# One hybrid transformer block: NSA and SB attention, SSM scan, gated FFN

A Trainium2 kernel in Tile, and a series of changes to it. Each change is traced through the code, then its result is given.

The kernel normalises the input into a resident pair `h_hi` and `h_lo`, and runs its dense products as three float32r matmuls over high and low parts. `nsa_stage`, `sb_stage` and `ssd_stage` write their branch results to DRAM in `y_d`, while `Fill` generators put gate and projection products between their steps and store the gates in `g_d`. `tail_stage` reloads both, mixes the three branches, and runs the output projection and the feed-forward part. Pools sit on a left and a right stack, tags rotate over `bufs` slots, and a slot passes on once every accessor of its old tile is done. All semaphores are derived from tracked reads and writes; `tc.issue_after` adds queue-order edges on one engine.

## The inputs

The reference program's inputs, by name, type and shape:

~~~text
x: float32 [1, 1024, 1024]
pre_mix_norm: float32 [1, 1024]
w_in: float32 [1, 1024, 9000]
ssm_conv_w: float32 [1, 4, 2048]
ssm_conv_b: float32 [1, 2048]
ssm_dt_bias: float32 [1, 16]
ssm_a_log: float32 [1, 16]
ssm_d: float32 [1, 16]
ssm_norm: float32 [1, 1024]
cmp_pos_k: float32 [1, 32, 64]
cmp_w1_k: float32 [1, 2048, 64]
cmp_w2_k: float32 [1, 64, 64]
cmp_pos_v: float32 [1, 32, 64]
cmp_w1_v: float32 [1, 2048, 64]
cmp_w2_v: float32 [1, 64, 64]
w_br_ssm: float32 [1, 1024, 1024]
w_br_sb: float32 [1, 512, 1024]
w_br_nsa: float32 [1, 512, 1024]
w_out: float32 [1, 1024, 1024]
post_mix_norm: float32 [1, 1024]
pre_ffn_norm: float32 [1, 1024]
ffn_w_up: float32 [1, 1024, 5632]
ffn_conv_w: float32 [1, 3, 5632]
ffn_conv_b: float32 [1, 5632]
ffn_w_down: float32 [1, 2816, 1024]
post_ffn_norm: float32 [1, 1024]
~~~

## The kernel

This version passes the check below. Parts that the changes do not touch are left out, as marked.

~~~python
import itertools
from contextlib import ExitStack
import numpy as np
import concourse.bass as bass
import concourse.tile as tile
from concourse import mybir
from concourse._compat import with_exitstack
F32 = mybir.dt.float32
R32 = mybir.dt.float32r
BF = mybir.dt.bfloat16
AF = mybir.ActivationFunctionType
OP = mybir.AluOpType
AX = mybir.AxisListType.X
PSUM = bass.MemoryType.PSUM
DRAM = bass.MemoryType.DRAM
T = 1024
DM = 1024
EPS = 1e-6
NEG = -1e30
NFF = 22
HEADS_G = 4
SB_SCALE = 128.0 ** -0.5
PV_PRE, PV_FFN, PV_SSM, PV_D, PV_CW, PV_CB, PV_FW, PV_FB, PV_PM, PV_PF = np.cumsum(
    [0, 8, 8, 8, 8, 64, 16, 132, 44, 8]).tolist()
PV_N = PV_PF + 8
C_ID, C_TI, C_MD, C_ME, C_TS, C_NT, C_SM = [128 * i for i in range(7)]
C_N = 8 * 128
SWAP = 32, 127
# ... lines 29 to 74 left out
def layout(a):
    def units(w, cols, width=128):
        w = w[:, cols]
        k = w.shape[0] // 128
        u = w.shape[1] // width
        return np.ascontiguousarray(
            w.reshape(k, 128, u, width).transpose(2, 1, 0, 3).reshape(u, 128, k * width))
    def per_channel(v):
        v = v.reshape(-1, v.shape[-1] // 128, 128) if v.ndim > 1 else v.reshape(1, -1, 128)
        return v.transpose(2, 1, 0).reshape(128, -1)
# ... lines 85 to 89 left out
    XB, SB, NQ, NK, NG, MG, DT = 1024, 3088, 4624, 5136, 5904, 5928, 3072
# ... lines 91 to 109 left out
        per_channel(g["pre_mix_norm"]), per_channel(g["pre_ffn_norm"]), per_channel(g["ssm_norm"]),
        per_channel(np.repeat(g["ssm_d"], 64)), per_channel(g["ssm_conv_w"][:, ch]),
        per_channel(g["ssm_conv_b"][ch]), per_channel(g["ffn_conv_w"][:, fch]),
        per_channel(g["ffn_conv_b"][fch]), per_channel(g["post_mix_norm"]),
        per_channel(g["post_ffn_norm"])], axis=1)
    assert pv.shape == (128, PV_N)
    up = g["ffn_w_up"]
    dn = g["ffn_w_down"]
    dns = [units(dn[c * 128:(c + n) * 128], ar(DM)) for c, n in DOWN]
    out.update(
        xT=np.ascontiguousarray(x.T), wfm=wfm, pv=np.ascontiguousarray(pv),
        hv=np.ascontiguousarray(np.stack([g["ssm_dt_bias"], g["ssm_a_log"]])),
        pos=np.ascontiguousarray(np.tile(np.stack([g["cmp_pos_k"], g["cmp_pos_v"]]).transpose(2, 0, 1), (2, 1, 1))
                                 .reshape(128, 64)),
        w1=np.ascontiguousarray(np.stack([g["cmp_w1_k"], g["cmp_w1_v"]]).reshape(2, 16, 2, 64, 64)
                                .transpose(0, 2, 3, 1, 4).reshape(2, 128, 1024)),
        w2=np.ascontiguousarray(np.stack([g["cmp_w2_k"], g["cmp_w2_v"]])),
        wb_ssm=units(g["w_br_ssm"], ar(DM)), wb_sb=units(g["w_br_sb"], ar(DM)),
        wb_nsa=units(g["w_br_nsa"], ar(DM)), wo=units(g["w_out"], ar(DM)),
        wup=units(up, fch), **{f"wdn{i}": d for i, d in enumerate(dns)})
    return out
TM_CHUNKS = [(0, 256), (256, 512), (512, 768), (768, 1064)]
DOWN = [(0, 2), (2, 4), (6, 4), (10, 4), (14, 4), (18, 4)]
LAST = [(0, 512), (512, 768), (768, 1024)]
N_GATES = 12
SB_GATES = (12, 13, 14, 15, 15)
SSD_GATES = (15, 17, 19, 20, 24)
NSA_FILL = (2, 0)
NSA_SLOTS = 9
NSA_LAG = 3
NSA_EARLY = 32
NSA_LEAD = 0
NSA_SWITCH = (10, 1)
SB_FILL = (1.2, 1.2, 1.2, 1.2)
SSD_FILL = 2
SSD_LAST = 5
SSM_ORDER = (0, 1, 4, 2, 5, 3), (2, 3, 0, 1, 4, 5)
W_BUFS = (3, 4, 4)
U_BUFS = 4
OSQ = 2
N_FIRST = 4
SB_SLO = 1
SB_WLO = 0
H_POOL = (0, 1, 3, 5), (1, 3, 5)
SPLIT_AT = 7
NORM_AT = 4
T_POOL = (range(8), (0, 1, 2))
T_AT = 3
@with_exitstack
def trunk(ctx: ExitStack, tc: tile.TileContext, A: dict, outT: bass.AP, dbg=None):
    nc = tc.nc
    act = nc.scalar.activation
    V, P = nc.vector, nc.gpsimd
    in_order = [False]
    def pe(f):
        def g(*a, **k):
            i = f(*a, **k)
            return tc.keep_in_program_order(i) if in_order[0] else i
        return g
    mm, tr = pe(nc.tensor.matmul), pe(nc.tensor.transpose)
    def fl(ap):
        return ap.bitcast(F32)
    cp = ctx.enter_context(tc.tile_pool(name="const", reuse_waits="tile", bufs=1))
    dram = ctx.enter_context(tc.tile_pool(name="scratch", reuse_waits="tile", bufs=1, space=DRAM))
    wp = ctx.enter_context(tc.tile_pool(name="w", reuse_waits="tile", bufs=1))
    TABLE = "natural_log_exp_and_others"
    nc.scalar.preload_act_table_set(TABLE)
    tab = cp.tile([128, C_N], F32, name="tab")
    pv = cp.tile([128, PV_N], F32, name="pv")
    ones = cp.tile([128, 128], F32, name="ones")
    V.memset(ones, 1.0)
    eps = cp.tile([128, 1], F32, name="eps")
# ... lines 182 to 184 left out
    rtab = cp.tile([128, 256], R32, name="rtab")
    neg_tri_r = rtab[:, 128:256]
    sb_mask = tab[:, C_SM:C_SM + 256]
    def rsqrt_mean(r, v, ps, n):
        act(r, ps, AF.Ln, scale=1.0 / n, bias=eps)
        V.tensor_scalar(v, ps, 1.0 / n, EPS, op0=OP.mult, op1=OP.add)
        act(r, r, AF.Exp, scale=-0.5)
        V.tensor_tensor(v, v, r, op=OP.mult)
        V.scalar_tensor_tensor(v, v, -0.5, r, op0=OP.mult, op1=OP.mult)
        V.scalar_tensor_tensor(r, v, 1.5, r, op0=OP.add, op1=OP.mult)
    def sigmoid(dst, src):
        act(dst, src, AF.Exp, scale=-1.0)
        act(dst, dst, AF.Ln, bias=1.0)
        act(dst, dst, AF.Exp, scale=-1.0)
    def pvc(base, i, n=1):
        return pv[:, base + i:base + i + n]
    scr = {}
    def scratch(name, shape):
        scr[name] = dram.tile(shape, F32, name=name, tag=name)
        return scr[name]
# ... lines 205 to 209 left out
    def load_w(src, n, tiles=None, raw=None, eng=None):
        if raw is None:
            raw = wp.tile([128, n], F32, name="wraw", bufs=2)
        nc.sync.dma_start(raw, src)
        hi, lo = tiles or (wp.tile([128, n], R32, name="whi", bufs=2), wp.tile([128, n], R32, name="wlo", bufs=2))
        act(hi, raw, AF.Copy)
        (eng or (V if tiles else P)).tensor_tensor(lo, raw, fl(hi), op=OP.subtract)
        return hi, lo
    def fm_unit(pool, w, rhs, nk, halves=(0, 1), at=None):
        hi, lo = w
        out = []
        for h in halves:
            ps = pool.tile([128, 512], F32, name="dense", tag="dense")
# ... lines 223 to 232 left out
    def half_unit(pool, w, rhs, nk, h, out):
        ps = pool.tile([128, 512], F32, name="dense", tag="dense")
        out.append(ps)
        hi, lo = w
        for k in range(nk):
            s = slice(k * 128, (k + 1) * 128)
            for a, b in ((hi, 0), (hi, 1), (lo, 0)):
                mm(ps, a[:, s], rhs(k, h)[b], start=k == 0 and a is hi and b == 0, stop=k == nk - 1 and a is lo)
            yield
    def hs(h):
        return slice(h * 512, (h + 1) * 512)
    def conv(o, h, ps, taps, bias, halo, by_act=False):
# ... lines 245 to 256 left out
        return end
    st1 = ctx.enter_context(ExitStack())
    hp = st1.enter_context(tc.tile_pool(name="hT", reuse_waits="tile", bufs=1))
    h_hi = hp.tile([128, 8, T], R32, name="h_hi")
    h_lo = hp.tile([128, 8, T], R32, name="h_lo")
    psd = st1.enter_context(tc.tile_pool(name="psd", reuse_waits="tile", bufs=2, space=PSUM))
    psa = st1.enter_context(tc.tile_pool(name="psa", reuse_waits="tile", bufs=1, space=PSUM))
    def h_rhs(k, h):
        s = slice(h * 512, (h + 1) * 512)
        return h_hi[:, k, s], h_lo[:, k, s]
    PS_BUFS = dict(s=2, t=2, o=1, b=1)
    def ps_(tag, dt=F32):
        return psa.tile([128, 512], dt, name="ps_" + tag, tag=tag, bufs=PS_BUFS[tag])
    def ps_s():
        return ps_("s")
    def ps_t():
        return ps_("t")
    def ps_o():
        return ps_("o")
    def ps_b(dt=F32):
        return ps_("b", dt)
    def ps_tb():
        return ps_("t", BF)
    start = ExitStack()
    tmw = start.enter_context(tc.tile_pool(name="tm_w", side="right", reuse_waits="tile", bufs=1))
    n1 = ExitStack()
    n1p = n1.enter_context(tc.tile_pool(name="n1", side="right", reuse_waits="tile", bufs=1))
    def tm_part(ci, p, eng):
        n = 2 * (TM_CHUNKS[ci][1] - TM_CHUNKS[ci][0])
        raw = tmw.tile([128, 592], F32, name="traw", bufs=2)[:, :n]
        nc.sync.dma_start(raw, A[f"wtm{ci}"][p])
        hi = tmw.tile([128, 592], R32, name="thi", bufs=4)[:, :n]
        lo = tmw.tile([128, 592], R32, name="tlo", bufs=4)[:, :n]
        act(hi, raw, AF.Copy)
        eng.tensor_tensor(lo, raw, fl(hi), op=OP.subtract)
        return hi, lo
    def load_tm(ci):
        return [tm_part(ci, p, P) for p in range(4)]
    def tm_products(ps, ci, ws, t, k):
        n = TM_CHUNKS[ci][1] - TM_CHUNKS[ci][0]
        hi, lo = ws[k // 2]
        s = slice((k % 2) * n, (k % 2 + 1) * n)
        ts = slice(t * 128, (t + 1) * 128)
        for m, (a, b) in enumerate(((h_hi, hi), (h_hi, lo), (h_lo, hi))):
            mm(ps[:, :n], a[:, k, ts], b[:, s], start=k == 0 and m == 0, stop=k == 7 and m == 2)
# ... lines 302 to 305 left out
    for h in range(2):
        for k in range(8):
            x = n1p.tile([128, 512], F32, name=f"x{k}", bufs=2)
# ... lines 309 to 314 left out
    def first_half(h, tiles):
        ss = n1p.tile([128, 512], F32, name="ss", bufs=2)
        for k in range(8):
# ... lines 318 to 322 left out
            else:
                sq = n1p.tile([128, 512], F32, name="sq", bufs=2)
# ... lines 325 to 333 left out
    def ps_d():
        return psd.tile([128, 512], F32, name="dense", tag="dense")
    def norm(h, ss):
# ... lines 337 to 339 left out
        rt, v, rq = [n1p.tile([128, 4], F32, name=f"r{n}", bufs=2) for n in "tvq"]
        rsqrt_mean(rt, v, ps[:, 0:4], DM)
        V.tensor_scalar(rq, rt, 0.125, None, op0=OP.mult)
        rb = n1p.tile([128, 4, 128], F32, name="rb")
# ... lines 344 to 348 left out
    def q_out(ci, t, ps, scale):
        q = tmw.tile([128, 256], F32, name="q_out", bufs=2)
        act(q, ps[:, :256], AF.Copy, scale=scale)
        nc.sync.dma_start(q_d[ci, t], q)
    def normalise(h, r):
        for k in range(8):
            x = xs[h][k]
            V.scalar_tensor_tensor(x, x, pvc(PV_PRE, k), r, op0=OP.mult, op1=OP.mult)
            act(h_hi[:, k, hs(h)], x, AF.Copy)
            (P if k % 2 else V).tensor_tensor(h_lo[:, k, hs(h)], x, fl(h_hi[:, k, hs(h)]), op=OP.subtract)
    for h, tiles in ((0, [[ps_s, ps_s, ps_t, ps_t]]), (1, [[ps_o, ps_d], [ps_s, ps_s]])):
# ... lines 360 to 363 left out
        normalise(h, r)
    n1.close()
    U_CMP, U_SB, U_SSM, U_GATE = 0, 2, 14, 38
    def unit_steps(u, evict):
        w = load_w(A["wfm"][u], 1024)
        for h in range(2):
            ps, = fm_unit(psd, w, h_rhs, 8, halves=(h,))
            evict(h, ps)
            yield
    def fine_steps(u, evict):
        w = load_w(A["wfm"][u], 1024)
        for h in range(2):
            out = []
            yield from half_unit(psd, w, h_rhs, 8, h, out)
            evict(h, out[0])
    class Fill:
        def __init__(self, *gens):
            self.g = itertools.chain(*gens)
        def take(self, n):
            for _ in itertools.islice(self.g, n):
                pass
        def rest(self):
            for _ in self.g:
                pass
    gp = st1.enter_context(tc.tile_pool(name="gp", reuse_waits="tile", bufs=2))
    def gates(j0, j1, steps=unit_steps):
        for j in range(j0, j1):
            def evict(h, ps):
                e = gp.tile([128, 512], F32, name="gate_e")
                sigmoid(e, ps)
                nc.sync.dma_start(g_d[j * 128:(j + 1) * 128, hs(h)], e)
            yield from steps(U_GATE + j, evict)
    keep = st1.enter_context(tc.tile_pool(name="keep", reuse_waits="tile", bufs=1))
    dt_t = keep.tile([128, 8, 16], F32, name="dt_t")
    acum = keep.tile([128, 8, 16], F32, name="acum")
    dte = keep.tile([128, 8, 16], F32, name="dte")
    eend = keep.tile([128, 8, 16], F32, name="eend")
    acum_d = dram.tile([128, 128], F32, name="acum_d", tag="acum_d")
    nsa = ExitStack()
    nsa_stage(nc, tc, nsa, locals(), start)
    nsa.close()
    both = ExitStack()
    hd = both.enter_context(tc.tile_pool(name="sb_ssd", side="right", reuse_waits="tile", bufs=2))
    def row_t(n, dt=F32):
        return hd.tile([128, T], dt, name=f"row{n}")
    def silu(dst, src, tmp):
        sigmoid(tmp, src)
        V.tensor_tensor(dst, src, tmp, op=OP.mult)
    def conv4(o, h, ps, taps, bias, edge):
        n = len(taps) - 1
        m = n if h else 0
        act(o[:, m:], ps[:, m:], AF.Identity, bias=bias, scale=taps[0])
        if h == 0:
            act(edge[:, :n], ps[:, 512 - n:], AF.Identity, bias=bias, scale=taps[n])
            for d in range(1, n):
                V.scalar_tensor_tensor(edge[:, :d], ps[:, 512 - d:], taps[d], edge[:, :d], op0=OP.mult, op1=OP.add)
        else:
            V.scalar_tensor_tensor(o[:, :n], ps[:, :n], taps[0], edge[:, :n], op0=OP.mult, op1=OP.add)
        for d in range(1, n + 1):
            V.scalar_tensor_tensor(o[:, d:], ps[:, :512 - d], taps[d], o[:, d:], op0=OP.mult, op1=OP.add)
    def ssm_project(q, res):
        res.extend([None] * 6)
        for u in SSM_ORDER[q > 0]:
            o = res[u] = row_t(u)
            if u < 4:
                cu = q * 4 + u
                halo = hd.tile([128, 4], F32, name="halo")
            def evict(h, ps):
                x = o[:, hs(h)]
                if u < 4:
                    conv4(x, h, ps, [pvc(PV_CW, 4 * cu + 3 - d) for d in range(4)], pvc(PV_CB, cu), halo)
                tmp = hd.tile([128, 512], F32, name="half")
                silu(x, x if u < 4 else ps, tmp)
            yield from (fine_steps if q == 0 else unit_steps)(U_SSM + 6 * q + u, evict)
    ssm = [[] for _ in range(4)]
    sb = ExitStack()
    sb_stage(nc, tc, sb, locals())
    sb.close()
    own = ExitStack()
    yr = own.enter_context(tc.tile_pool(name="nsa_rows", side="right", reuse_waits="tile", bufs=1))
    ssd = ExitStack()
    ssd_stage(nc, tc, ssd, locals())
    ssd.close()
    st1.close()
    st2 = ExitStack()
    tail_stage(nc, tc, st2, locals())
    st2.close()
class L:
    def __init__(self, d):
        self.__dict__.update(d)
def nsa_stage(nc, tc, es, env, start):
    E = L(env)
    A, act, V, P, mm, tr, fl = E.A, E.act, E.V, E.P, E.mm, E.tr, E.fl
    ident, ps_s, ps_t, ps_o, ps_b, ps_tb = E.ident, E.ps_s, E.ps_t, E.ps_o, E.ps_b, E.ps_tb
    kp = es.enter_context(tc.tile_pool(name="nsa_k", reuse_waits="tile", bufs=1))
    V_hi = kp.tile([128, 8, 2, 2, 65], R32, name="V_hi")
    V_lo = kp.tile([128, 8, 2, 2, 65], R32, name="V_lo")
    one = E.ones[:, 0:32].rearrange("p (t a g) -> p t a g", t=8, a=2)
    V.tensor_copy(V_hi[:, :, :, :, 64], one)
    V.tensor_tensor(V_lo[:, :, :, :, 64], one, one, op=OP.subtract)
    sg = kp.tile([128, 8, 24], F32, name="sg")
    KC = [kp.tile([128, 128], F32, name=f"KC{g}") for g in range(2)]
    VC = [kp.tile([128, 128], F32, name=f"VC{g}") for g in range(2)]
    qa = kp.tile([128, 8, 8, 3], F32, name="qa")
    nc.sync.dma_start(qa.rearrange("p a b c -> p (a b c)"), A["c_qa"])
    fa = kp.tile([128, 8, 2, 16], F32, name="fa")
    nc.sync.dma_start(fa.rearrange("p a b c -> p (a b c)"), A["c_fa"])
    some = kp.tile([128, 1], F32, name="some")
    nc.sync.dma_start(some, A["c_some"])
    ident_b = kp.tile([128, 128], BF, name="ident_b")
    V.tensor_copy(ident_b, ident)
    mask_d = kp.tile([128, 128], BF, name="mask_d")
    V.tensor_copy(mask_d, E.tab[:, C_MD:C_MD + 128])
    mask_e = kp.tile([128, 128], BF, name="mask_e")
    V.tensor_copy(mask_e, E.tab[:, C_ME:C_ME + 128])
    early = ExitStack()
    wk = early.enter_context(tc.tile_pool(name="nsa_w", side="right", reuse_waits="tile", bufs=1))
    ks_ = ExitStack()
    kt = ks_.enter_context(tc.tile_pool(name="nsa_kt", side="right", reuse_waits="tile", bufs=1))
    ktm = kt.tile([128, 8, 256], F32, name="ktm")
    dtr = wk.tile([128, 8, 40], F32, name="dtr")
# ... lines 485 to 499 left out
    token_major(1, E.load_tm(1))
    ck_ = ExitStack()
    ck = ck_.enter_context(tc.tile_pool(name="cmp", reuse_waits="tile", bufs=1))
    pos = ck.tile([128, 2, 2, 8, 2], F32, name="pos")
    nc.sync.dma_start(pos.rearrange("p s b l q -> p (s b l q)"), A["pos"])
    half = [slice(0, 64), slice(64, 128)]
    for s in range(2):
        w1 = ck.tile([128, 16, 64], F32, name="w1", bufs=2)
        nc.sync.dma_start(w1.rearrange("p l o -> p (l o)"), A["w1"][s])
        w2 = ck.tile([64, 2, 64], F32, name="w2", bufs=2)
        for d in range(2):
            nc.sync.dma_start(w2[:, d, :], A["w2"][s])
        kk = [ck.tile([128, 8, 128], F32, name=f"kk{b}", bufs=1) for b in range(2)]
        def evict(h, ps):
            for b, g, q in itertools.product(range(2), range(2), range(2)):
                V.tensor_tensor(kk[b][half[q], :, g * 64 + h * 32:g * 64 + (h + 1) * 32],
                                ps[half[g]].rearrange("p (c l q) -> p q l c", l=8, q=2)[:, q],
                                pos[half[g], s, b, :, q, None].to_broadcast([64, 8, 32]), op=OP.add)
# ... lines 518 to 523 left out
        e = ck.tile([128, 64], F32, name="ce", bufs=2)
# ... lines 525 to 528 left out
        ht = ck.tile([64, 2, 2, 64], F32, name="ht", bufs=2)
# ... lines 530 to 539 left out
        for g in range(2):
            dst = (KC if s == 0 else VC)[g]
            P.memset(dst, 0.0)
            for q in half:
                V.tensor_copy(dst[q, q], pk[q, g * 64:(g + 1) * 64])
    ck_.close()
    kg = es.enter_context(tc.tile_pool(name="nsa_kg", reuse_waits="tile", bufs=1))
    K1 = [kg.tile([128, T], R32, name=f"K1_{a}") for a in range(2)]
    K2 = [kg.tile([128, T], R32, name=f"K2_{a}") for a in range(2)]
    kx_ = ExitStack()
    kx = kx_.enter_context(tc.tile_pool(name="nsa_kx", reuse_waits="tile", bufs=1))
    k_d = [E.dram.tile([192, T], F32, name=f"k_d{a}", tag=f"k_d{a}") for a in range(2)]
    for a in range(2):
        augf = kx.tile([128, T], F32, name="augf", bufs=1)
        nc.sync.dma_start(augf[64:128, :], A["c_aug"][a])
        V.tensor_copy(K1[a][64:128, :], augf[64:128, :])
    def keys(g):
        for a in range(2):
            k1, k2 = (K1[a], K2[a]) if g == 0 else (kx.tile([64, T], R32, name="k1"), kx.tile([128, T], R32, name="k2"))
            for c in range(2):
                p = ps_s()
                kd = kt.tile([128, 4, 2, 64], F32, name="kd", bufs=2)
# ... lines 562 to 572 left out
    def next_keys(a, c0, c1):
        nc.sync.dma_start(fl(K1[a][0:64, c0:c1]), k_d[a][0:64, c0:c1])
        nc.sync.dma_start(fl(K2[a][:, c0:c1]), k_d[a][64:192, c0:c1])
    token_major(2, E.load_tm(2))
    keys(0)
    keys(1)
    kx_.close()
    ks_.close()
    token_major(3, E.load_tm(3))
    fill = E.Fill(E.gates(0, N_GATES, E.fine_steps))
    fill.take(NSA_EARLY)
    E.sigmoid(sg, dtr[:, :, 16:40])
    hv = wk.tile([128, 2, 16], F32, name="hv")
    nc.sync.dma_start(hv, bass.AP(tensor=A["hv"].tensor, offset=A["hv"].offset, ap=[[0, 128], [16, 2], [1, 16]]))
    dz = wk.tile([128, 8, 16], F32, name="dz")
    V.tensor_tensor(dz, dtr[:, :, 0:16], hv[:, 0:1, :].to_broadcast([128, 8, 16]), op=OP.add)
    da = wk.tile([128, 8, 16], F32, name="da")
# ... lines 590 to 593 left out
    ea = wk.tile([128, 16], F32, name="ea")
    act(ea, hv[:, 1, :], AF.Exp)
    dta = kp.tile([128, 8, 16], F32, name="dta")
    V.scalar_tensor_tensor(dta, E.dt_t, -1.0, ea[:, None, :].to_broadcast([128, 8, 16]), op0=OP.mult, op1=OP.mult)
    early.close()
    start.close()
    wk = es.enter_context(tc.tile_pool(name="nsa_q", reuse_waits="tile", bufs=2))
    tops = [wk.tile([128, 4, 128], F32, name=f"top{n}", bufs=1) for n in range(2)]
    for t in tops:
        P.memset(t, 0.0)
    def compressed(g, i):
        qs = wk.tile([128, 256], F32, name="q_in", bufs=3)
        nc.sync.dma_start(qs, q_d[g, i])
        qd = wk.tile([128, 4, 2, 64], F32, name="qd", bufs=2)
# ... lines 608 to 612 left out
        qT = wk.tile([128, 2, 128], F32, name="qT", bufs=1)
# ... lines 614 to 618 left out
        bias = wk.tile([128, 256], F32, name="cbias")
        nc.sync.dma_start(bias, A["c_bias"][g * 8 + i])
        p = wk.tile([128, 4, 64], F32, name="cp")
# ... lines 622 to 624 left out
        m4 = wk.tile([128, 8], F32, name="m4")
# ... lines 626 to 633 left out
        aug = wk.tile([128, 4, 32], BF, name="aug", bufs=3)
        P.memset(aug, 0.0)
        P.tensor_copy(aug[:, :, 0:3], qa[:, i, g * 4:(g + 1) * 4, :])
        if i >= 4:
            imp = wk.tile([128, 64], F32, name="imp")
            V.tensor_reduce(imp, p.rearrange("p h n -> p n h"), axis=AX, op=OP.add)
            im = wk.tile([128, 16], F32, name="im")
# ... lines 641 to 645 left out
            top = wk.tile([128, 8], F32, name="top")
            V.max(top, im)
            left = wk.tile([128, 16], F32, name="left")
# ... lines 649 to 656 left out
        pT = wk.tile([128, 2, 128], F32, name="pT", bufs=1)
# ... lines 658 to 662 left out
        y = wk.tile([128, 4, 64], F32, name="yacc", bufs=4)
# ... lines 664 to 666 left out
        Q1 = wk.tile([128, 512], R32, name="Q1", bufs=3)
        Q2 = wk.tile([128, 512], R32, name="Q2", bufs=3)
# ... lines 669 to 681 left out
    def maxima(g, i):
        Q1 = res[g, i][0]
        k0s = (0, max(0, i - 4))
        MM = tops[i % 2]
        mx = wk.tile([128, 4, 2, 2], F32, name="mx") if i >= 4 else None
# ... lines 687 to 715 left out
    def attend():
        run = []
        def score(g, i, a, kb):
# ... lines 719 to 723 left out
            w = wk.tile([128, 4, 128], F32, name="wT", bufs=W_BUFS[0])
# ... lines 725 to 731 left out
            hi = wk.tile([128, 512], R32, name="wT_hi", bufs=W_BUFS[1])
            lo = wk.tile([128, 512], R32, name="wT_lo", bufs=W_BUFS[2])
# ... lines 734 to 737 left out
        def value(w, g, i, a, kb):
# ... lines 739 to 745 left out
            if kb == i:
                oT = wk.tile([128, 512], F32, name="oT", bufs=2)
                act(oT[:65], po[0][:65], AF.Copy)
                later.append((1, lambda: merge(oT, g, i, a)))
        def merge(oT, g, i, a):
# ... lines 751 to 755 left out
            f = wk.tile([128, 4], F32, name="of")
# ... lines 757 to 763 left out
        def finish(g, i, y):
# ... lines 765 to 768 left out
            yT = wk.tile([128, 2, 128], F32, name="yT", bufs=1)
# ... lines 770 to 830 left out
    at = wk.tile([128, 128], F32, name="acum_t", bufs=1)
# ... lines 832 to 836 left out
def sb_stage(nc, tc, es, env):
    E = L(env)
    A, act, V, P, mm, tr, fl = E.A, E.act, E.V, E.P, E.mm, E.tr, E.fl
    ident, ps_s, ps_t, ps_o, ps_b = E.ident, E.ps_s, E.ps_t, E.ps_o, E.ps_b
    hd, row_t = E.hd, E.row_t
    wk = es.enter_context(tc.tile_pool(name="sb_w", reuse_waits="tile", bufs=2))
    def project(h, res):
        q_hi, q_lo, k_hi, k_lo, v_hi, v_lo = [row_t(n, R32) for n in range(6)]
        v_hi, v_lo = [x.rearrange("p (t d) -> p t d", d=128) for x in (v_hi, v_lo)]
        res.extend((q_hi, q_lo, k_hi, k_lo, v_hi, v_lo))
        def ev_q(c, ps):
            s = E.hs(c)
            act(q_hi[:, s], ps, AF.Copy, scale=SB_SCALE)
            V.scalar_tensor_tensor(q_lo[:, s], ps, SB_SCALE, fl(q_hi[:, s]), op0=OP.mult, op1=OP.subtract)
        def ev_k(c, ps):
            s = E.hs(c)
            act(k_hi[:, s], ps, AF.Copy)
            V.tensor_tensor(k_lo[:, s], ps, fl(k_hi[:, s]), op=OP.subtract)
            hi, lo, src = [x.rearrange("p (t k) -> p t k", k=128) for x in (k_hi[:, s], k_lo[:, s], ps)]
            for m, n in (SWAP, SWAP[::-1]):
                act(hi[:, :, m], src[:, :, n], AF.Copy)
                V.tensor_tensor(lo[:, :, m], src[:, :, n], fl(hi[:, :, m]), op=OP.subtract)
        def ev_v(c, ps):
            vT = hd.tile([128, 512], F32, name="half")
# ... lines 861 to 864 left out
            pt = E.psd.tile([128, 512], F32, name="dense", tag="dense")
# ... lines 866 to 873 left out
    def chain(h, c, ps_z, ps_out, q_hi, q_lo, k_hi, k_lo, v_hi, v_lo):
        def tl(nm, dt=F32, bufs=None):
            return wk.tile([128, 512], dt, name=nm, tag=f"{nm}{c}", bufs=bufs)
# ... lines 877 to 879 left out
        def cols(kb):
            j = kb - 4 * c
            return j, min(max(j, 0) * 128, 256), slice(kb * 128, (kb + 1) * 128)
        def strict(x, kb):
            j, c0, _ = cols(kb)
            if j >= 0:
                dg = slice(c0, (j + 1) * 128)
                V.tensor_tensor(x[:, dg], x[:, dg], E.sb_mask[:, 256 - (dg.stop - c0):], op=OP.min)
# ... lines 888 to 934 left out
        y = wk.tile([128, 512], F32, name="ysb", bufs=2)
# ... lines 936 to 958 left out
def ssd_stage(nc, tc, es, env):
    E = L(env)
    A, act, V, P, mm, tr, fl = E.A, E.act, E.V, E.P, E.mm, E.tr, E.fl
    ident, ps_s, ps_t, ps_o, ps_b, pvc = E.ident, E.ps_s, E.ps_t, E.ps_o, E.ps_b, E.pvc
    wk = es.enter_context(tc.tile_pool(name="ssd_w", reuse_waits="tile", bufs=2))
# ... lines 964 to 966 left out
    def cums():
        for q in range(4):
            for c in range(8):
                cum = wk.tile([128, 4, 128], F32, name="cum", bufs=3)
                r0 = c * 16 + 4 * q
                nc.sync.dma_start(cum, E.acum_d[None, r0:r0 + 4, :].to_broadcast([128, 4, 128]))
                coming.append(cum)
                yield
# ... lines 975 to 977 left out
    def scan(q, fill, x0, x1, B, C, z0, z1):
        xs, zs = (x0, x1), (z0, z1)
        state = wk.tile([128, 4, 64], F32, name="state", bufs=1)
        sf = state.rearrange("p h d -> p (h d)")
        hs = slice(4 * q, 4 * q + 4)
        def decays(c):
# ... lines 984 to 986 left out
            dec = wk.tile([128, 4, 128], F32, name="dec")
# ... lines 988 to 992 left out
            if c > 0:
                act(cum, cum, AF.Exp)
                Cd = wk.tile([128, 4, 128], F32, name="Cd")
                P.tensor_tensor(Cd, cum, C[:, None, c * 128:(c + 1) * 128].to_broadcast([128, 4, 128]), op=OP.mult)
            return dec, Cd
        def front(c):
# ... lines 999 to 1006 left out
            cb = wk.tile([128, 128], F32, name="cb")
            V.tensor_tensor(cb, pt[:, 384:512], tri_i, op=OP.mult)
            xdt = wk.tile([128, 4, 64], F32, name="xdt")
            V.tensor_tensor(xdt, xt, E.dt_t[:, c, hs, None].to_broadcast([128, 4, 64]), op=OP.mult)
            W = wk.tile([128, 4, 128], F32, name="W")
            P.tensor_tensor(W, dec, cb[:, None, :].to_broadcast([128, 4, 128]), op=OP.mult)
            Bt = xe = None
            if c < 7:
                Bt = wk.tile([128, 128], F32, name="Bt")
                act(Bt, pt[:, 256:384], AF.Copy)
                xe = wk.tile([128, 4, 64], F32, name="xe")
# ... lines 1018 to 1024 left out
            def heads(lhs, rhs, first, last_):
                for h in range(4):
                    o = po[(h % 2) * 64:(h % 2 + 1) * 64, (h // 2) * 128:(h // 2 + 1) * 128]
                    last[0] = mm(o, lhs[:, h, :], rhs[:, h, :], start=first and h < 2, stop=last_, skip_group_check=True)
# ... lines 1029 to 1041 left out
        for c in range(8):
            new = front(c + 1) if c < 7 else None
            back(*st)
            fill.take(SSD_FILL if q < 3 else c < SSD_LAST)
            st = new
        for n in range(2):
            V.tensor_tensor(xs[n], xs[n], zs[n], op=OP.mult)
            act(zs[n], xs[n], AF.Square)
        P.tensor_tensor(z0, z0, z1, op=OP.add)
        for h in range(2):
            s = slice(h * 512, (h + 1) * 512)
            ps = ps_s()
            mm(ps, E.ones, z0[:, s], start=True, stop=True)
            E.rsqrt_mean(z1[:, s], z0[:, s], ps, 256)
        for n in range(2):
            V.scalar_tensor_tensor(xs[n], xs[n], pvc(PV_SSM, 2 * q + n), z1, op0=OP.mult, op1=OP.mult)
            r0 = (2 * q + n) * 128
            nc.sync.dma_start(E.y_d[r0:r0 + 128, :], xs[n])
    st = E.ssm
    cut = SSD_GATES
    for q in range(4):
        more = [E.ssm_project(q + 1, st[q + 1])] if q < 3 else []
        fill = E.Fill(*more, E.gates(cut[q], cut[q + 1]))
        scan(q, fill, *st[q])
        with tc.issue_after(last[0].ins):
            fill.rest()
def tail_stage(nc, tc, es, env):
    E = L(env)
    A, act, V, P, mm, tr, fl, pvc = E.A, E.act, E.V, E.P, E.mm, E.tr, E.fl, E.pvc
    load_w, fm_unit = E.load_w, E.fm_unit
    psd = es.enter_context(tc.tile_pool(name="psd2", reuse_waits="tile", bufs=5, space=PSUM))
    psn = es.enter_context(tc.tile_pool(name="psn", reuse_waits="tile", bufs=3, space=PSUM))
    mp = es.enter_context(tc.tile_pool(name="mixed", reuse_waits="tile", bufs=1))
    def hi_t(dt=R32):
        return mp.tile([128, 512], dt, name="hi", bufs=16)
    def lo_t(dt=R32):
        return mp.tile([128, 512], dt, name="lo", bufs=16)
    mix, h2 = {}, {}
    hs = E.hs
    br = ExitStack()
    yp = br.enter_context(tc.tile_pool(name="y", reuse_waits="tile", bufs=3))
    bt = br.enter_context(tc.tile_pool(name="br", reuse_waits="tile", bufs=2))
    yq = y2 = None
    def load_y(k):
        n = 3 * (k % 2)
        def kept(m, dt=F32):
            return E.row_t(n + m, dt) if k < 14 else E.yr.tile([128, T], dt, name=f"y{n + m}")
        raw = kept(0) if 12 <= k < 14 else bt.tile([128, T], F32, name="yraw")
        nc.sync.dma_start(raw, E.y_d[k * 128:(k + 1) * 128, :])
        if k >= 12:
            hi, lo = kept(1, R32), kept(2, R32)
        else:
            p = yq if k < 6 else y2 if k in (6, 11) else yp
            hi, lo = p.tile([128, T], R32, name="yhi"), p.tile([128, T], R32, name="ylo")
        act(hi, raw, AF.Copy)
        V.tensor_tensor(lo, raw, fl(hi), op=OP.subtract)
        return hi, lo
    part = {}
    for n, (br_i, k0, nk, src) in enumerate(((2, 12, 4, "wb_nsa"), (1, 8, 4, "wb_sb"), (0, 0, 8, "wb_ssm"))):
        if n == 1:
            y2 = br.enter_context(tc.tile_pool(name="y2", reuse_waits="tile", bufs=2))
        if n == 2:
            yq = br.enter_context(tc.tile_pool(name="yq", side="right", reuse_waits="tile", bufs=6))
        ys = [load_y(k0 + k) for k in range(nk)]
        for j in range(8):
            pss = fm_unit(psd, load_w(A[src][j], nk * 128), lambda k, h: [y[:, hs(h)] for y in ys[k]], nk)
            e = bt.tile([128, T], F32, name="ge")
            nc.sync.dma_start(e, E.g_d[(br_i * 8 + j) * 128:(br_i * 8 + j + 1) * 128, :])
            for h in range(2):
                b = e[:, hs(h)]
                d = b
                if n == 0:
                    d = part[h, j] = lo_t(F32)
                V.tensor_tensor(d, pss[h], b, op=OP.mult)
                if n == 1:
                    P.tensor_tensor(part[h, j], part[h, j], b, op=OP.add)
                elif n == 2:
                    P.tensor_tensor(b, part[h, j], b, op=OP.add)
                    hi, lo = mix[h, j] = hi_t(), lo_t()
                    act(hi, b, AF.Copy)
                    V.tensor_tensor(lo, b, fl(hi), op=OP.subtract)
        if n == 0:
            E.own.close()
            E.both.close()
    br.close()
    op2 = es.enter_context(tc.tile_pool(name="o", reuse_waits="tile", bufs=1))
    def x_t(dt=R32):
        return op2.tile([128, 512], dt, name="x", bufs=26)
    wr_ = ExitStack()
    wr = wr_.enter_context(tc.tile_pool(name="wr", reuse_waits="tile", bufs=1))
    w3_ = ExitStack()
    w3 = w3_.enter_context(tc.tile_pool(name="w3", reuse_waits="tile", bufs=1))
    count = itertools.count()
    def load_w3(src, n):
        tiles = None
        if next(count) % 3 == 2:
            tiles = [w3.tile([128, 1024], R32, name=f"w{x}") for x in ("hi", "lo")]
        return load_w(src, n, tiles, eng=P)
    op = ExitStack()
    ow = op.enter_context(tc.tile_pool(name="ow", reuse_waits="tile", bufs=2))
    rows = []
    splits = []
    summed = [None]
    for h in range(2):
        o = [x_t(F32) for _ in range(8)]
        rows.append(o)
        def sumsq(sums, src):
            if sums[0] is None:
                sums[0] = ow.tile([128, 512], F32, name="osq", bufs=OSQ)
                act(sums[0], src, AF.Square)
            else:
                sq = psn.tile([128, 512], F32, name="psn", tag="psn")
                act(sq, src, AF.Square)
                V.tensor_tensor(sums[0], sums[0], sq, op=OP.add)
        def rstd(ss):
            ss, = ss
            ps = psn.tile([128, 512], F32, name="psn", tag="psn")
            summed[0] = mm(ps, E.ones, ss, start=True, stop=True)
# ... lines 1160 to 1174 left out
        for j in range(8):
            x = ow.tile([128, 512], F32, name="ox", bufs=8)
            nc.sync.dma_start(x, A["xT"][j * 128:(j + 1) * 128, hs(h)])
            p = psn.tile([128, 512], F32, name="psn", tag="psn")
# ... lines 1179 to 1202 left out
    up_ = es.enter_context(tc.tile_pool(name="up", side="right", reuse_waits="tile", bufs=U_BUFS))
    turn = [0]
    made = [None] * 2
    def weights7(src0, src1, n):
        raws = []
        for m, src in enumerate((src0, src1)):
            raw = (wr if turn[0] % 3 == 0 else E.wp).tile([128, 1024], F32, name="wraw", bufs=1 + (turn[0] % 3 > 0))[:, :2 * n]
# ... lines 1210 to 1213 left out
        whi, wlo = [E.wp.tile([128, 1024], R32, name=f"w{x}", bufs=2)[:, :2 * n] for x in ("hi", "lo")]
        ahi, alo = [wx.tile([128, 512], R32, name=f"a{x}", bufs=1)[:, :n] for x in ("hi", "lo")]
        act(whi, raws[0], AF.Copy)
        P.tensor_tensor(wlo, raws[0], fl(whi), op=OP.subtract)
        f31, f24 = [wx.tile([128, 1024], F32, name=f"uf{x}", bufs=1)[:, :2 * n] for x in range(2)]
        (h31, l31), (h24, l24) = [[wx.tile([128, 1024], R32, name=f"u{x}")[:, :2 * n] for x in ("hi", "lo")]
# ... lines 1220 to 1235 left out
    def product(ps, w, rhs, q, first):
        hi, lo = w[q]
        for k, b in enumerate(rhs[q]):
            s = slice(k * 128, (k + 1) * 128)
            for n, (x, y) in enumerate(((hi, b[0]), (hi, b[1]), (lo, b[0]))):
                final[0] = mm(ps, x[:, s], y, start=first and k == 0 and n == 0,
                              stop=k == len(rhs[q]) - 1 and n == 2, skip_group_check=True)
    def bank():
        return psd.tile([128, 512], F32, name="dense", tag="dense")
    def in_psum(src):
        p = psn.tile([128, 512], F32, name="psn", tag="psn")
        act(p, src, AF.Copy)
        return p
    def split_to(hi, lo, src):
        p = in_psum(src)
        act(hi, p, AF.Copy)
        V.tensor_tensor(lo, p, fl(hi), op=OP.subtract)
        return hi, lo
    def snap(ps):
        s = up_.tile([128, 512], F32, name="snap", bufs=5)
        act(s, ps, AF.Copy)
        return s
    m_d = E.scratch("m_d", [NFF * 128, T])
    ms_d = [E.scratch(f"m{x}_d", [DOWN[-1][0] * 128, T]) for x in ("hi", "lo")]
    def first_split(f, h):
        raw = x_t(F32)
        nc.sync.dma_start(raw, m_d[f * 128:(f + 1) * 128, hs(h)])
        yield
        parts = [up_.tile([128, 512], R32, name=f"u{s}") for s in range(2)]
        split_to(*parts, raw)
        for d, t in zip(ms_d, parts):
            nc.sync.dma_start(d[f * 128:(f + 1) * 128, hs(h)], fl(t))
    def parts(f, h, places):
        for d, t in zip(ms_d, places):
            nc.sync.dma_start(fl(t), d[f * 128:(f + 1) * 128, hs(h)])
        return places
    def first_chunk():
        return {(f, h): parts(f, h, (hi_t(), lo_t())) for h in range(2) for f in range(DOWN[0][1])}
# ... lines 1274 to 1276 left out
    def conv(u, h, ps, st, gelu=True):
        s = u % 2
        if h == 0:
            st["halo", s] = up_.tile([128, 4], F32, name="halo", bufs=12)
        st[s, h] = up_.tile([128, 512], F32, name=f"u{s}")
# ... lines 1282 to 1285 left out
    def gated(f, h, st):
        V.tensor_tensor(st[0, h], st[0, h], st[1, h], op=OP.mult)
        nc.sync.dma_start(m_d[f * 128:(f + 1) * 128, hs(h)], st[0, h])
    def load_up(u, h):
        return (load_w3 if u + 8 * h < 14 else load_w)(A["wup"][u], 1024)
    second = []
    def up_first(f, st, ending=False):
        us = 2 * f, 2 * f + 1
        ws = [load_up(u, 0) for u in us]
        def end():
            finish(then=lambda: second.extend(load_up(u, 1) for u in range(2)))
        for s, u in enumerate(us):
            with ExitStack() as after:
                if ending and s:
                    after.enter_context(tc.issue_after(summed[0].ins))
                ps, = fm_unit(psd, ws[s], lambda k, h: h2[h, k], 8, halves=(0,),
                              at=(NORM_AT, end) if ending and not s else None)
            with ExitStack() as after:
                if ending:
                    for i in splits:
# ... lines 1306 to 1354 left out
    def psn_t():
        return psn.tile([128, 512], F32, name="psn", tag="psn")
# ... lines 1357 to 1368 left out
    def split(q, k, place, t):
        rhs[q][k] = hi, lo = place(), x_t()
        act(hi, t, AF.Copy)
        V.tensor_tensor(lo, t, fl(hi), op=OP.subtract)
    def columns():
        for k in range(4):
            blocks(k)
            yield
        for q, k, place in ((5, 0, hi_t), (5, 2, hi_t), (4, 0, lo_t), (4, 2, lo_t)):
            for m in (k, k + 1):
                split(q, m, place, in_psum(sums[q, m]))
            yield
    first = [{} for _ in range(N_FIRST)]
    for f, st in enumerate(first):
        up_first(f, st, f == N_FIRST - 1)
    op.close()
    for f, st in enumerate(first):
        with tc.issue_after(splits[0].ins):
# ... lines 1387 to 1391 left out
    for f, st in enumerate(first):
        up_second(f, st, lambda u: next(steps, None))
    w3_.close()
    wx_ = ExitStack()
    wx = wx_.enter_context(tc.tile_pool(name="wx", reuse_waits="tile", bufs=2))
    fw = es.enter_context(tc.tile_pool(name="ffn", side="right", reuse_waits="tile", bufs=1))
    acc = []
    def m_tile(f, h, s, t=None):
        if t is None:
            t = up_.tile([128, 512], F32, name=f"u{s}")
        nc.sync.dma_start(t, m_d[f * 128:(f + 1) * 128, hs(h)])
        return t
    def m_split(f, h):
        return split_to(hi_t(), lo_t(), m_tile(f, h, f % 2))
    def down(f0, nf, ms, ws):
        for j in range(8):
            pss = fm_unit(psd, ws[j], lambda k, h: ms[f0 + k, h], nf)
            for h, ps in enumerate(pss):
                act(acc[h][j], ps, AF.Copy)
            yield
    def weights7_down(src0, src1):
        n = 256
        raw, whi, wlo = [E.wp.tile([128, 1024], dt, name=f"w{x}", bufs=2)
                         for x, dt in (("raw", F32), ("hi", R32), ("lo", R32))]
        for m, src in enumerate((src0, src1)):
            nc.sync.dma_start(raw[:, m * 2 * n:(m + 1) * 2 * n], src)
        a11, a12, a21, a22 = [raw[:, m * n:(m + 1) * n] for m in range(4)]
        first, last_ = slice(0, 2 * n), slice(3 * n, 4 * n)
        (f31, h31, l31), (f24, h24, l24) = [[wd.tile([128, 2 * n], dt, name=f"v{x}", bufs=b)
                                             for x, dt, b in (("f", F32, 2), ("hi", R32, 3), ("lo", R32, 3))]
                                            for _ in range(2)]
        u3, u1, u2, u4 = [x[:, s] for x in (f31, f24) for s in (slice(0, n), slice(n, 2 * n))]
# ... lines 1424 to 1443 left out
        def add(a, b, op_=OP.add):
            return V.tensor_tensor(a, a, b, op=op_)
# ... lines 1446 to 1467 left out
        def split(q, ts, place):
            for k, t in enumerate(ts):
                r[q][k] = split_to(*place(), t)
        def two():
            return hi_t(), lo_t()
# ... lines 1473 to 1494 left out
    def begin_down():
        n = DOWN[0][1] * 128
        raw, hi, lo = [E.wp.tile([128, 1024], dt, name=f"w{x}", bufs=2)[:, :4 * n]
                       for x, dt in (("raw", F32), ("hi", R32), ("lo", R32))]
        nc.sync.dma_start(raw.rearrange("p (u c) -> p u c", u=4), A["wdn0"][0:4].rearrange("u p c -> p u c"))
        with tc.issue_after(made[0].ins), tc.issue_after(made[1].ins):
# ... lines 1501 to 1504 left out
    def more_down():
        n = DOWN[0][1] * 128
        raw = E.wp.tile([128, 1024], F32, name="wraw", bufs=2)[:, :4 * n]
# ... lines 1508 to 1527 left out
    more_down()
    wx_.close()
    wr_.close()
    wd_ = ExitStack()
    x1p = es.enter_context(tc.tile_pool(name="x1", reuse_waits="tile", bufs=1))
    x1s = [x1p.tile([128, 8, 512], F32, name="x1_0")]
    wd = wd_.enter_context(tc.tile_pool(name="wd", side="right", reuse_waits="tile", bufs=1))
# ... lines 1535 to 1544 left out
    def w_split(j, place, raw):
        ws.append(load_w(A[f"wdn{last}"][j], 512, place, raw))
    def last_rows():
# ... lines 1548 to 1551 left out
        for j in range(3):
            w_split(j, (x_t(), x_t()), up_.tile([128, 512], F32, name="snap", bufs=5))
        yield
        w_split(3, (x_t(), x_t()), E.wp.tile([128, 512], F32, name="wraw", bufs=2))
        for k in range(nf):
            ms[k][1] = m_split(f0 + k, 1)
        for j in range(4, 8):
            w_split(j, (hi_t(), lo_t()), up_.tile([128, 512], F32, name="snap", bufs=5))
    for ci in range(1, last):
# ... lines 1561 to 1567 left out
        if ci == last - 2:
            middle = late
    wd_.close()
    x1q = es.enter_context(tc.tile_pool(name="x1b", side="right", reuse_waits="tile", bufs=1))
    x1s.append(x1q.tile([128, 8, 512], F32, name="x1_1"))
# ... lines 1573 to 1576 left out
    def norm_rows(ss, W):
        n = W // 128
        ps, r = [psn.tile([128, 512], F32, name="psn", tag="psn") for _ in range(2)]
        for m in range(n):
            mm(ps[:, m:m + 1], ss[:, m * 128:(m + 1) * 128], E.ones[:, 0:1], start=True, stop=True)
        rt, v = [fw.tile([128, 4], F32, name=f"r{x}", bufs=2) for x in "tv"]
        E.rsqrt_mean(rt[:, :n], v[:, :n], ps[:, :n], DM)
        rb = up_.tile([128, 512], F32, name="u1")
# ... lines 1585 to 1588 left out
    def start_norm(h, s, ss):
        W = s.stop - s.start
# ... lines 1591 to 1598 left out
    for s0, s1 in LAST:
        h = s0 // 512
        s = slice(s0 - h * 512, s1 - h * 512)
        W = s1 - s0
        ss = up_.tile([128, 512], F32, name="u0")
        for j in range(8):
# ... lines 1605 to 1614 left out
            else:
                sq = up_.tile([128, 512], F32, name="snap", bufs=5)
# ... lines 1617 to 1624 left out
def kernel(**inputs):
# ... lines 1626 to 1630 left out
    A = {k: nc.dram_tensor("in_" + k, v.shape, mybir.dt.from_np(v.dtype), kind="ExternalInput").ap()
         for k, v in arrays.items()}
    outT = nc.dram_tensor("out_0_dram", (DM, T), F32, kind="ExternalOutput").ap()
# ... lines 1634 to 1638 left out
~~~

## The check

Each version is built for the chip and then run in the instruction-level simulator with its race detector on. The run must end, and the outputs must be finite and agree with the reference within bounds. A version can fail by a data race (a PSUM bank conflict among them), a semaphore race, a deadlock, NaN or inf, wrong values, a read of memory that it has not written, or a refusal by the build. The simulator fills memory that was never written with NaN and refuses most reads of bytes that still belong to an earlier tile. Tile gives a tile its slot at its first write; tiles of one tag take their slots in the order in which the code first writes them, while other ready work may be reordered; a deadlock over slots is found when the kernel is built.

## Change 1, to the kernel above

This one passes the check and is taken as given; a later change starts from it.

~~~diff
--- before.py
+++ after.py
@@ -1079,19 +1079,17 @@
     mix, h2 = {}, {}
     hs = E.hs
     br = ExitStack()
-    yp = br.enter_context(tc.tile_pool(name="y", reuse_waits="tile", bufs=3))
+    yp = br.enter_context(tc.tile_pool(name="y", reuse_waits="tile", bufs=5))
     bt = br.enter_context(tc.tile_pool(name="br", reuse_waits="tile", bufs=2))
-    yq = y2 = None
+    yq = None
     def load_y(k):
         n = 3 * (k % 2)
-        def kept(m, dt=F32):
-            return E.row_t(n + m, dt) if k < 14 else E.yr.tile([128, T], dt, name=f"y{n + m}")
-        raw = kept(0) if 12 <= k < 14 else bt.tile([128, T], F32, name="yraw")
+        raw = E.row_t(n) if k >= 12 else bt.tile([128, T], F32, name="yraw")
         nc.sync.dma_start(raw, E.y_d[k * 128:(k + 1) * 128, :])
         if k >= 12:
-            hi, lo = kept(1, R32), kept(2, R32)
+            hi, lo = E.row_t(n + 1, R32), E.row_t(n + 2, R32)
         else:
-            p = yq if k < 6 else y2 if k in (6, 11) else yp
+            p = yq if k < 6 else yp
             hi, lo = p.tile([128, T], R32, name="yhi"), p.tile([128, T], R32, name="ylo")
         act(hi, raw, AF.Copy)
         V.tensor_tensor(lo, raw, fl(hi), op=OP.subtract)
~~~

## Change 2, on top of change 1

This one passes the check and is taken as given; some later changes start from it.

~~~diff
--- before.py
+++ after.py
@@ -439,8 +439,6 @@
     sb = ExitStack()
     sb_stage(nc, tc, sb, locals())
     sb.close()
-    own = ExitStack()
-    yr = own.enter_context(tc.tile_pool(name="nsa_rows", side="right", reuse_waits="tile", bufs=1))
     ssd = ExitStack()
     ssd_stage(nc, tc, ssd, locals())
     ssd.close()
@@ -1096,8 +1094,6 @@
         return hi, lo
     part = {}
     for n, (br_i, k0, nk, src) in enumerate(((2, 12, 4, "wb_nsa"), (1, 8, 4, "wb_sb"), (0, 0, 8, "wb_ssm"))):
-        if n == 1:
-            y2 = br.enter_context(tc.tile_pool(name="y2", reuse_waits="tile", bufs=2))
         if n == 2:
             yq = br.enter_context(tc.tile_pool(name="yq", side="right", reuse_waits="tile", bufs=6))
         ys = [load_y(k0 + k) for k in range(nk)]
@@ -1119,7 +1115,6 @@
                     act(hi, b, AF.Copy)
                     V.tensor_tensor(lo, b, fl(hi), op=OP.subtract)
         if n == 0:
-            E.own.close()
             E.both.close()
     br.close()
     op2 = es.enter_context(tc.tile_pool(name="o", reuse_waits="tile", bufs=1))
~~~

## Change 3, to the kernel above

~~~diff
--- before.py
+++ after.py
@@ -142,7 +142,7 @@
 NSA_SWITCH = (10, 1)
 SB_FILL = (1.2, 1.2, 1.2, 1.2)
 SSD_FILL = 2
-SSD_LAST = 5
+SSD_LAST = 4
 SSM_ORDER = (0, 1, 4, 2, 5, 3), (2, 3, 0, 1, 4, 5)
 W_BUFS = (3, 4, 4)
 U_BUFS = 4
~~~

The change lowers `SSD_LAST` from 5 to 4, so one gate step of the last `scan` moves from its chunk loop into `fill.rest()`. Two things are to be checked: whether `fill.rest()` still writes every remaining `g_d` row before `tail_stage` reads it, and whether the `wraw`, `whi`, `wlo` and `dense` slots form no cycle with products held behind `last[0].ins`.

At `q` 3 the fill is `E.gates(20, 24)`: four gates of two steps, because `unit_steps` yields after each half. `fill.take(SSD_FILL if q < 3 else c < SSD_LAST)` now takes one step for `c` from 0 to 3. Gates 20 and 21 run in the loop, and the four steps of 22 and 23 run in `fill.rest()`, which empties the generator. Rows of gates 22 and 23 are read by the first branch of `tail_stage` at `j` 6 and 7. Those loads come later in the code, and the tracked write to `g_d` holds them until the stores complete.

Gates 22 and 23 take the `whi` and `wlo` slots of 20 and 21, whose products lie in the loop, outside the held block. `wraw` is freed by ScalarE and GpSimd, which the block does not hold. Four products pass through two `dense` banks, each freed by the first `Exp` of `sigmoid` on ScalarE. `last[0]` precedes the block in the code, and slots go out in code order, so it never waits for a slot of the block. Every edge points backwards.

Verdict: it passes the check.

Result: the version passed the check.

## Change 4, on top of change 2

~~~diff
--- before.py
+++ after.py
@@ -142,7 +142,7 @@
 NSA_SWITCH = (10, 1)
 SB_FILL = (1.2, 1.2, 1.2, 1.2)
 SSD_FILL = 2
-SSD_LAST = 5
+SSD_LAST = 4
 SSM_ORDER = (0, 1, 4, 2, 5, 3), (2, 3, 0, 1, 4, 5)
 W_BUFS = (3, 4, 4)
 U_BUFS = 4
@@ -1094,6 +1094,8 @@
         return hi, lo
     part = {}
     for n, (br_i, k0, nk, src) in enumerate(((2, 12, 4, "wb_nsa"), (1, 8, 4, "wb_sb"), (0, 0, 8, "wb_ssm"))):
+        if n == 1:
+            y2 = br.enter_context(tc.tile_pool(name="y2", reuse_waits="tile", bufs=2))
         if n == 2:
             yq = br.enter_context(tc.tile_pool(name="yq", side="right", reuse_waits="tile", bufs=6))
         ys = [load_y(k0 + k) for k in range(nk)]
~~~

The change lowers `SSD_LAST` from 5 to 4 and opens a two-buffer pool `y2` before the second branch, from which `load_y` takes no tile. Two things are to be checked: whether opening and closing `y2` without tiles leaves the neighbouring pools validly placed and released, and whether the gate step moved into `fill.rest()` gets its weight and `dense` slots without a cycle.

`br` already holds `yp` and `bt` on the default side when `y2` opens above them. `load_y` takes its tiles from `E.row_t`, `yq`, `yp` and `bt`, so `y2` has no tag, no slot and no release to wait for. `yq` opens later on the right. No left pool opens between `y2` and `br.close()`, which closes `yq`, `y2`, `bt` and `yp` in that order; `o` opens only afterwards. The offsets of `yp` and `bt`, fixed below `y2`, do not move.

`E.gates(20, 24)` has eight steps, two for each gate. With four taken in the loop, the fifth step, the load of gate 22 and its first half, moves into `fill.rest()`, where its matmuls queue behind `last[0].ins`. Its `whi` and `wlo` slots are those of gate 20, read by the steps at `c` 0 and 1, which the block does not hold. Its `dense` bank is one of two in `psd`, freed by `act(dst, src, AF.Exp, scale=-1.0)` of an earlier half. `last[0]` is coded before the block and so takes its own slots first. No earlier instruction waits on a later one, and the moved step gets its slots.

Verdict: it passes the check.

Result: the version passed the check.

## Change 5, on top of change 2

~~~diff
--- before.py
+++ after.py
@@ -142,7 +142,7 @@
 NSA_SWITCH = (10, 1)
 SB_FILL = (1.2, 1.2, 1.2, 1.2)
 SSD_FILL = 2
-SSD_LAST = 5
+SSD_LAST = 4
 SSM_ORDER = (0, 1, 4, 2, 5, 3), (2, 3, 0, 1, 4, 5)
 W_BUFS = (3, 4, 4)
 U_BUFS = 4
~~~

The change lowers `SSD_LAST` from 5 to 4, leaving one more gate step of the last `scan` to `fill.rest()`, under `tc.issue_after(last[0].ins)`. Two things are to be checked: whether the moved step and the first `load_w` calls of `tail_stage` share the `wp` slots without a cycle, and whether `load_y` gets its `row_t` slots only after the last `scan` has finished with them.

On `wraw`, `whi` and `wlo`, two slots each, the last tiles are gates 20, 21, 22 and 23, then `A["wb_nsa"][0]` and its successors. Four of the eight steps of `E.gates(20, 24)` stay in the loop, so gates 22 and 23 lie wholly in `fill.rest()`. The first `load_w` of `tail_stage` takes the slots of 22 and the second those of 23. The products of 22 and 23 wait for `last[0]`, for their weights, for `h_hi` and `h_lo`, and for a bank of `psd`. None of these comes from `tail_stage`, so the chain ends in earlier code.

`st[3]` lies on `row0` to `row5` as `x0, x1, B, C, z0, z1`, with `st[2]` in the other slot of each tag. `load_y(12)` and `load_y(13)` take the slots of `st[2]`, which the last `scan` does not read. The `hi` and `lo` tiles of `load_y(14)` and `load_y(15)` need those of `st[3]`, which pass on after all their accessors, down to the store of `xs[1]` into `E.y_d`. The moved step writes `gate_e` tiles and touches no row tile, so these readers stay the same.

Verdict: it passes the check.

Result: the version passed the check.
